# A change to a kernel

A Trainium2 kernel in raw Bass. Each change is traced through the code before it is run; then its result is given, and at the end why.

## The inputs

From the reference program:

~~~python
D_MODEL = 1024
BATCH = 1
SEQ = 256
DEPTH = 1
PLE_DIM = 256
HEAD_DIM = 64
FOX_HEADS = 8
RWKV_HEADS = 8
FOX_WIDTH = FOX_HEADS * HEAD_DIM
RWKV_WIDTH = RWKV_HEADS * HEAD_DIM
MIX_WIDTH = FOX_WIDTH + RWKV_WIDTH
Q_BLOCK = 128
DECAY_LORA = 64
ICLR_LORA = 64
GATE_LORA = 128
FOX_IN = 4 * FOX_WIDTH + FOX_HEADS
RWKV_IN = 3 * RWKV_WIDTH + DECAY_LORA + ICLR_LORA + GATE_LORA
IN_WIDTH = FOX_IN + RWKV_IN
FOX_SPLIT_IDX = (FOX_WIDTH, 2 * FOX_WIDTH, 3 * FOX_WIDTH, 4 * FOX_WIDTH)
RWKV_SPLIT_IDX = (RWKV_WIDTH, 2 * RWKV_WIDTH, 3 * RWKV_WIDTH,
                  3 * RWKV_WIDTH + DECAY_LORA, 3 * RWKV_WIDTH + DECAY_LORA + ICLR_LORA)
N_EXPERTS = 32
TOP_K = 4
EXPERT_FF = 1024
SWIGLU_LIMIT = 7.0
SWIGLU_ALPHA = 1.702
MOE_BLOCK = 256
NORM_EPS = 1e-6
GN_EPS = 64e-5
kernel_name = "fox_rwkv7_hybrid_moe_ple_block"
~~~

The reference program's inputs, by name, type and shape:

~~~text
x: float32 [1, 256, 1024]
p: float32 [1, 1, 256, 256]
mix_norm: float32 [1, 1024]
w_in: float32 [1, 1024, 3848]
fox_f_bias: float32 [1, 8]
fox_q_norm: float32 [1, 64]
fox_k_norm: float32 [1, 64]
rwkv_mu: float32 [1, 1792]
rwkv_w0: float32 [1, 512]
rwkv_w2: float32 [1, 64, 512]
rwkv_a0: float32 [1, 512]
rwkv_a2: float32 [1, 64, 512]
rwkv_g2: float32 [1, 128, 512]
rwkv_k_k: float32 [1, 512]
rwkv_k_a: float32 [1, 512]
rwkv_r_k: float32 [1, 8, 64]
rwkv_ln_w: float32 [1, 512]
rwkv_ln_b: float32 [1, 512]
w_out: float32 [1, 1024, 1024]
moe_norm: float32 [1, 1024]
w_router: float32 [1, 1024, 32]
b_router: float32 [1, 32]
w_gu: float32 [1, 32, 1024, 2048]
b_gu: float32 [1, 32, 2048]
w_down: float32 [1, 32, 1024, 1024]
b_down: float32 [1, 32, 1024]
ple_norm: float32 [1, 1024]
w_ple_gate: float32 [1, 1024, 1024]
w_ple_proj: float32 [1, 256, 1024]
final_norm: float32 [1024]
~~~

## The kernel

This version passes the check below. Parts that the changes do not touch are left out, as marked.

~~~python
from contextlib import ExitStack
import concourse.bass as bass
from concourse import mybir
F32 = mybir.dt.float32
F16 = mybir.dt.float16
I32 = mybir.dt.int32
ALU = mybir.AluOpType
ACT = mybir.ActivationFunctionType
AX = mybir.AxisListType
P = 128
D = 1024
SEQ = 256
# ... lines 13 to 15 left out
HD = 64
NHEAD = 8
NJ = NHEAD * HD // P
CH = 64
NC = SEQ // CH
NE = 32
# ... lines 22 to 31 left out
NITEM = NE + SEQ * TOPK // SLOTS
# ... lines 33 to 36 left out
PLACE = (8, 9, 0, 1, 2, 10, 3, 6, 11, 7, 4, 5, 12, 13, 14)
# ... lines 38 to 42 left out
Z_PIECE = [0] * 2 + [1] * 4 + [2] * 4 + [3] * 4 + [4] * 4 + [5] * 4 + [6] * 4
NZ = len(Z_PIECE)
N_SHIFT = 14
Z_DONE = [2, 6, 10, 14, 18, 22, 26, NZ + 3]
def layout(spec):
    at, out = 0, {}
    for name, n in spec:
        out[name] = (at, at + n)
        at += n
    return out, at
CONST, NCONST = layout([("blk", P), ("inclT", CH), ("strictT", CH), ("m0", CH)]
                       + [(f"m{k}T", CH) for k in range(6)]
                       + [("eye", CH), ("causal", P), ("reset", SEQ), ("tri", P), ("ones", SEQ),
                          ("iota_s", 2 * SLOTS), ("delta", NHEAD), ("iota_i", IW), ("thr", 1), ("eval", P),
                          ("far", P)])
PARAM, NPARAM = layout([("mix", KD), ("moe", KD), ("ple", KD), ("mu", N_SHIFT), ("w0", NJ), ("a0", NJ), ("k_k", NJ),
                        ("k_a", NJ), ("r_k", NJ), ("ln_w", NJ), ("ln_b", NJ), ("qn", 1), ("kn", 1), ("fb", 1), ("ident", P)])
# ... lines 60 to 82 stand in the diff
    mixv += ON_VECTOR.get(kind, [])
    mixa += ON_SCALAR.get(kind, [])
# ... lines 85 to 92 stand in the diff
        mixv += [f"mx{n}"]
        mixa += [f"p{n}"]
    elif kind == "pt":
        mixv += [f"pr{n}"]
        mixa += [f"pt{n}"]
    elif kind == "o":
        mixv += [f"o{n}"]
    elif kind == "u":
        mixv += [f"u{n}"]
    elif kind == "d":
        mixv += [f"s{n}"]
    elif kind in ("x", "y"):
        mixa += [f"{kind}{n}"]
DVE_STEPS = (["init", "hn0", "hn1"] + [f"hT{k}" for k in range(0, KD, 2)]
             + [f"sh{n}" for n in range(6)] + ["ksq", "scan"] + [f"sh{n}" for n in range(6, 10)] + ["kmax", "kk", "bprod"]
             + [f"sh{n}" for n in range(10, 14)] + ["tildes"]
             + mixv + ["wr", "cent", "vsq", "mix", "xo00", "xo01", "half0", "T00", "xo10", "half1", "T01", "xo11",
# ... lines 110 to 116 stand in the diff
        def sb(name, shape, dt=F32):
            return ctx.enter_context(nc.sbuf_tensor(name, shape, dt))
        def sem(name):
            return ctx.enter_context(nc.semaphore(name))
        PS = ctx.enter_context(nc.psum_tensor("PS", [P, 8, 512], F32))
        PSF = PS[:, :, :].rearrange("p b n -> p (b n)")
        ring = sb("ring", [P, NSLOT, KD * PW])
        con = sb("con", [P, NCONST])
        prm = sb("prm", [P, NPARAM])
        xq = sb("xq", [P, TB * D])
        hT = sb("hT", [P, KD, SEQ])
        B = sb("B", [P, 15, D])
        FG = sb("FG", [P, NJ, SEQ])
# ... lines 130 to 132 left out
        lora = sb("lora", [P, 2 * FOXW])
# ... lines 134 to 136 left out
        S = sb("S", [P, 2, NJ * HD])
        XU = sb("XU", [P, 2, NJ * HD])
# ... lines 139 to 141 left out
        EI = sb("EI", [1, 64], I32)
# ... lines 143 to 151 left out
        def flat(i):
            return B[:, PLACE[i], :]
        def b4(i):
            return flat(i).rearrange("p (j t) -> p j t", j=NJ)
        def b16(i):
            return flat(i).rearrange("p (g c) -> p g c", g=NJ * NC)
        def bank(b, w=512):
            return PS[:, b, 0:w]
        def banks16(b):
            return PSF[:, b * 512:b * 512 + 1024].rearrange("p (g c) -> p g c", g=16)
        def two(b):
            return PSF[:, b * 512:b * 512 + 1024]
# ... lines 164 to 167 left out
        AR = B[:, PLACE[10]:PLACE[10] + 2, :].rearrange("p a n -> p (a n)").rearrange("p (g s c) -> p g s c", g=16, s=2)
        rzf = rz[:, :, :].rearrange("p a b -> p (a b)")[:, 0:1024]
        att = [a[:, 0:768].rearrange("p (h n) -> p h n", h=2) for a in (rzf, lora)]
        attT = flat(1)[:, 0:768]
# ... lines 172 to 179 left out
        wproj1 = LZ[:, :, :].rearrange("p a b -> p (a b)"), lora[:, 0:PW]
        pTt = XU[:, :, :].rearrange("p a n -> p (a n)").rearrange("p (k t) -> p k t", k=2)
# ... lines 182 to 186 left out
        def z_bank(n):
            return 2 if n == NZ + 2 else n % 4
# ... lines 189 to 195 left out
        LG = S[:, 1, 0:72].rearrange("p (b e) -> p b e", b=TB)
        LGR = S[:, 1, 72:144].rearrange("p (b e) -> p b e", b=TB)
        TOP = S[:, 1, 144:160].rearrange("p (b n) -> p b n", b=TB)
        CK = LZ[:, :, :].rearrange("p a b -> p (a b)")[:, 0:3 * P]
        SCORES = (6, 0, 6, 0)
        STATE_X, STATE_U, STATE_D, STATE_Y = (4 * 512 + SEQ * n for n in (0, 1, 0, 2))
        R = S[:, 0, :].rearrange("p (s e) -> p s e", e=NE)
        RR = aT.rearrange("p (s e) -> p s e", e=NE)
        RRT, GRT = lora[:, 0:SEQ], lora[:, SEQ:2 * SEQ]
        SEL4 = lora[:, 2 * SEQ:3 * SEQ].rearrange("p (b n) -> p b n", b=TB)
        OH = lora[:, 768:768 + IW]
        EF = lora[:, 848:848 + IW]
# ... lines 208 to 222 left out
        s_dve = sem("vector_steps_done")
        s_act = sem("scalar_steps_done")
# ... lines 225 to 249 left out
        dve_at, act_at = value(DVE_STEPS), value(ACT_STEPS)
# ... lines 251 to 257 left out
        tables = {"dve": (DVE_STEPS, s_dve), "act": (ACT_STEPS, s_act), "pe": (PE_STEPS, s_pe),
# ... lines 259 to 267 left out
        def _(sp):
# ... lines 269 to 273 left out
            for n in range(NSLOT):
                piece(n, t[f"wz{n}"], ZP[n][1])
                if n == 1:
                    sp.dma_start(con[:, :], t["con"]).then_inc(s_in, 16)
                    sp.dma_start(lora[:, :], t["lora"]).then_inc(s_aux, 16)
# ... lines 279 to 283 left out
            def after(n):
                sp.wait_ge(s_pe, pe_at[f"z{n}"])
            after(1)
            piece(6, t["wz6"], PW)
            after(5)
            piece(7, t["wz7"], PW)
            after(9)
            first_item(2)
            after(13)
            first_item(3)
            after(17)
# ... lines 295 to 301 stand in the diff
            sp.wait_ge(s_pe, pe_at[f"sc{NPAIR - 1}"])
            sp.dma_start(xq[:, :], t["x"]).then_inc(s_x2, 16)
            sp.wait_ge(s_pe, pe_at[f"y{NC - 1}"])
            for a in range(2):
                sp.dma_start(extra[a], t["we"][1, 3 + a]).then_inc(s_odd[a], 16)
            sp.wait_ge(s_dve, dve_at[f"o{NPAIR - 1}"])
            sp.dma_start(bT, t["bT"]).then_inc(s_bt, 16)
            sp.wait_ge(s_pe, pe_at["var"])
            sp.dma_start(bdn, t["bdn"]).then_inc(s_bd, 16)
            sp.dma_start(pTt.rearrange("p k t -> p (k t)"), t["pT"]).then_inc(s_ple, 16)
            sp.wait_ge(s_dve, dve_at["mix"])
# ... lines 313 to 329 left out
            pairs = sp.value_load(EI[0:1, NITEM + 2:NITEM + 3], min_val=NE // 2 - 2, max_val=NITEM // 2 - 2)
            last_pair = pairs + 1
# ... lines 332 to 352 left out
            with sp.Fori(EARLY, pairs) as p:
# ... lines 354 to 372 left out
        def _(pe):
            def fin(mm, name):
                finish(mm, "pe", name)
            blk = c_("blk")
            pe.wait_ge(s_prm, 16)
            for b in range(TB):
                pe.wait_ge(s_x[b], 16)
                pe.wait_ge(s_dve, dve_at[f"hn{b}"])
                for k in range(KD):
                    mm = pe.matmul(PS[:, k, b * P:(b + 1) * P], xs[:, b, k * P:(k + 1) * P], scale_x[b], start=True, stop=True)
                    if b == TB - 1:
                        fin(mm, f"hT{k}")
            pe.wait_ge(s_act, act_at[f"hT{KD - 1}"])
            pe.wait_ge(s_dve, dve_at[f"hT{KD - 2}"])
            def z(n, halves=(0, 1)):
                if n >= 4 and 0 in halves:
# ... lines 389 to 397 stand in the diff
                    pe.wait_ge(s_slot[piece % NSLOT], 16 * (piece // NSLOT + 1))
                if n == NZ:
                    pe.wait_ge(s_aux, 64)
                width = ZP[piece][1]
                w = ring[:, piece % NSLOT, 0:KD * width].rearrange("p (k c) -> p k c", k=KD)
                at = (n - Z_PIECE.index(piece)) * P if n < NZ else 0
                for k in range(4 * halves[0], 4 * halves[-1] + 4):
                    flags = dict(start=(k == 0), stop=(k == KD - 1))
                    if n < NZ:
                        mm = pe.matmul(bank(z_bank(n), SEQ), w[:, k, at:at + P], hT[:, k, :], **flags)
                    elif n == NZ:
                        mm = pe.matmul(PS[0:NHEAD, z_bank(n), 0:SEQ], wff[:, k, :], hT[:, k, :], **flags)
                    else:
                        b = n - NZ - 1
# ... lines 412 to 414 left out
            def sums(b0, src, name):
                for j in range(NJ):
                    mm = pe.matmul(PS[:, b0 + j // 2, (j % 2) * SEQ:(j % 2 + 1) * SEQ], blk, src[:, j, :],
# ... lines 418 to 421 left out
            pe.wait_ge(s_act, act_at["lz"])
            pe.wait_ge(s_aux, 64)
            for j in range(NJ):
                cols = slice((j % 2) * SEQ, (j % 2 + 1) * SEQ)
                pe.matmul(PS[:, 4 + j // 2, cols], lora[0:64, j * P:(j + 1) * P], LZ[0:64, 0, :], start=True, stop=True)
                mm = pe.matmul(PS[:, 6 + j // 2, cols], lora[64:P, j * P:(j + 1) * P], LZ[64:P, 0, :],
# ... lines 428 to 431 left out
            pe.wait_ge(s_act, act_at["swaa"])
            for j in range(NJ):
                mm = pe.matmul(PS[:, 4 + j // 2, (j % 2) * SEQ:(j % 2 + 1) * SEQ],
                               lora[:, FOXW + j * P:FOXW + (j + 1) * P], LZ[:, 1, :], start=True, stop=True)
# ... lines 436 to 438 left out
            sums(6, b4(7), "ssk")
            def half(h2):
                return slice(64 * h2, 64 * h2 + 64)
            def per_head(*products, n=CH):
                for g in range(16):
                    for b0, lhs, rhs, turned in products:
                        for h2 in range(2):
                            f = PSF[half(h2 ^ turned), b0 * 512 + g * n:b0 * 512 + (g + 1) * n]
                            mm = pe.matmul(f, lhs(half(h2), g), rhs(half(h2), g), start=True, stop=True)
                return mm
            def eye(rows, g):
                return prm[rows, PARAM["ident"][0] + rows.start:PARAM["ident"][0] + rows.stop]
# ... lines 451 to 502 stand in the diff
                    pe.wait_ge(s_dve, dve_at[f"tt{k - 1}"])
                    fin(per_head((4, blocks(4), blocks(14), 0)), f"tt{k}")
            def heads(kind, j):
                both = [(2 * j + h2, slice(64 * h2, 64 * h2 + 64)) for h2 in range(2)]
                if kind == "sc":
                    b0 = SCORES[j]
                    if j == 0:
                        pe.wait_ge(s_dve, dve_at["fc"])
# ... lines 511 to 518 stand in the diff
                        pe.matmul(PS[:, b0 + h2, 0:3 * P], con[r, a:a + 1].to_broadcast([8, P]), CK[r, :],
                                  start=True, stop=False, skip_group_check=True)
                    for b in range(TB):
                        for h2, (h, rows) in enumerate(both):
                            n = (b + 1) * P
                            mm = pe.matmul(PS[:, b0 + h2, b * P:b * P + n], QT[rows, j, b * P:(b + 1) * P], KT[rows, j, 0:n],
                                           start=False, stop=True, skip_group_check=True)
                elif kind == "pt":
                    pe.wait_ge(s_dve, dve_at[f"pr{j}"])
                    if j == 0:
                        pe.wait_ge(s_act, act_at[f"z{NZ + 1}"])
                        pe.wait_ge(s_act, act_at[f"z{NZ + 2}"])
                    else:
                        pe.wait_ge(s_dve, dve_at[f"o{j - 1}"])
                    for h2 in range(2):
                        for i in range(3):
                            a = 3 * h2 + i
                            mm = pe.transpose(PSF[:, 1024 + a * P:1024 + (a + 1) * P], att[j % 2][:, h2, i * P:(i + 1) * P], ident)
                else:
                    pe.wait_ge(s_act, act_at[f"pt{j}"])
                    for b, i in ((0, 0), (1, 1), (1, 2)):
                        for h2, (h, rows) in enumerate(both):
                            a = (3 * h2 + i) * P
                            mm = pe.matmul(PS[rows, 3, SEQ + b * P:SEQ + (b + 1) * P], FV[:, max(0, i - 1), h * HD:(h + 1) * HD],
# ... lines 543 to 555 stand in the diff
                    return lambda rows, g, j: b16(i)[rows, g, :]
                def of(x, s):
                    return lambda rows, g, j: x[rows, s, j * 64:(j + 1) * 64]
                def ar_(s):
                    return lambda rows, g, j: AR[rows, g, s, :]
                if kind == "x":
                    if c == 0:
# ... lines 563 to 572 stand in the diff
                else:
                    pe.wait_ge(s_dve, dve_at[f"u{c}"])
                    if c:
                        pe.wait_ge(s_act, act_at[f"y{c - 1}"])
                    mm = both(STATE_Y, [(of(S, c % 2), ar_(1)), (of(XU, 1), blk_(12)), (blk_(3), blk_(13))])
                fin(mm, f"{kind}{c}")
            for kind, n in MIX_ORDER:
                if kind == "zh":
                    z(n, halves=(0,))
                elif kind == "z":
                    z(n, halves=(1,) if ("zh", n) in MIX_ORDER else (0, 1))
                elif kind in ("q", "t", "tt"):
                    level(kind, n)
                elif kind in ("sc", "pt", "o"):
# ... lines 587 to 598 left out
            pe.wait_ge(s_act, act_at[f"y{NC - 1}"])
# ... lines 600 to 609 left out
            def x_transposes(b, q):
# ... lines 611 to 614 left out
                fin(mm, f"T{b}{q}")
# ... lines 616 to 631 left out
            pe.wait_ge(s_act, act_at["T10"])
            logits(1, fox)
            pe.wait_ge(s_act, act_at["T11"])
# ... lines 635 to 655 left out
            def overflow_rows():
                pe.wait_ge(s_act, act_at["pp2"])
# ... lines 658 to 670 left out
            def overflow_tables():
                pe.wait_ge(s_dve, dve_at["oh"])
                pe.wait_ge(s_act, act_at["grT"])
# ... lines 674 to 681 left out
            def start_sums():
                pe.wait_ge(s_bd, 16)
                for b in range(TB):
                    for q in range(2):
                        rows = slice(NE * (2 * q + b), NE * (2 * q + b) + NE)
                        pe.matmul(bank(2 * q + b), GRT[rows, b * P:(b + 1) * P], bdn[rows, q * 512:(q + 1) * 512],
# ... lines 688 to 700 left out
            def scatter():
                for b in range(TB):
                    for q in range(2):
                        rows = slice(64 * q, 64 * q + 64)
                        mm = pe.matmul(bank(2 * q + b), GTs[rows, b * P:(b + 1) * P], ysb[rows, :],
                                       start=False, stop=False, skip_group_check=True)
                mm.then_inc(s_scat, 1)
            def scatter_last():
                for b in range(TB):
                    for q in range(2):
                        rows = slice(64 * q, 64 * q + 64)
                        mm = pe.matmul(bank(2 * q + b), GTs[rows, b * P:(b + 1) * P], ysb[rows, :],
                                       start=False, stop=False, skip_group_check=True)
                    finish(mm, "tpe", f"s{b}")
            def product(i, odd, q, bank_, lhs, first):
# ... lines 716 to 723 left out
                for k in range(4):
                    for h in range(2):
                        mm = pe.matmul(PS[64 * h:64 * h + 64, bank_, :], lhs(4 * (q % 2) + k), w[:, k, h, :],
                                       start=(first and k == 0), stop=(q % 2 == 1 and k == 3))
                mm.then_inc(s_used, 1)
            def half_of(T):
                return lambda k: T[:, k % 4 * P + k // 4 * SLOTS:k % 4 * P + k // 4 * SLOTS + SLOTS]
# ... lines 731 to 780 left out
            pairs = pe.value_load(EI[0:1, NITEM + 2:NITEM + 3], min_val=NE // 2 - 2, max_val=NITEM // 2 - 2)
            last_pair = pairs + 1
            with pe.Fori(0, pairs) as p:
# ... lines 784 to 821 left out
        def _(act):
# ... lines 823 to 827 left out
            def fin(ins, name):
                finish(ins, "act", name)
            def pe_done(name):
                act.wait_ge(s_pe, pe_at[name])
# ... lines 832 to 837 left out
            for b in range(TB):
# ... lines 839 to 841 left out
                act.wait_ge(s_act, act_at[f"ssq{b}"])
# ... lines 843 to 845 left out
            for k in range(1, KD, 2):
                pe_done(f"hT{k}")
                fin(act.activation(hT[:, k, :], bank(k, SEQ), ACT.Copy, scale=p_("mix", k)), f"hT{k}")
            def z(n):
                pe_done(f"z{n}")
                if n < N_SHIFT:
                    if n >= 4:
                        act.wait_ge(s_dve, dve_at[f"sh{n - 4}"])
                    fin(act.activation(rz[:, n % 4, 1:SEQ + 1], bank(n % 4, SEQ), ACT.Copy), f"z{n}")
                elif n < 18:
                    fin(act.activation(QT[:, n - 14, :], bank(n % 4, SEQ), ACT.Copy), f"z{n}")
                elif n < 22:
                    fin(act.activation(KT[:, n - 18, :], bank(n % 4, SEQ), ACT.Copy), f"z{n}")
                elif n < NZ:
                    fin(act.activation(FG[:, n - 22, :], bank(n % 4, SEQ), ACT.Copy), f"z{n}")
                elif n == NZ:
                    fin(act.activation(tmp8[:, 0, :], PS[0:NHEAD, z_bank(n), 0:SEQ], ACT.Identity,
                                       bias=p_("fb")[0:NHEAD, :]), f"z{n}")
                else:
                    act.wait_ge(s_dve, dve_at["fc"])
                    fin(act.activation(FV[:, n - NZ - 1, :], bank(z_bank(n)), ACT.Copy, scale=0.5), f"z{n}")
# ... lines 867 to 872 left out
            pe_done("uwua")
            for j in range(NJ):
                cols = slice((j % 2) * SEQ, (j % 2 + 1) * SEQ)
                act.activation(b4(3)[:, j, :], PS[:, 4 + j // 2, cols], ACT.Sigmoid, bias=p_("w0", j))
                ins = act.activation(b4(4)[:, j, :], PS[:, 6 + j // 2, cols], ACT.Sigmoid, bias=p_("a0", j))
            fin(ins, "swaa")
            for n in range(7, 10):
                z(n)
            act.wait_ge(s_dve, dve_at["kmax"])
            link(act.activation(flat(7), flat(7), ACT.Ln, scale=2.0 ** 30))
            fin(act.activation(flat(7), flat(7), ACT.Exp, scale=-0.5, bias=epsc[:, 2:3]), "nk")
            act.wait_ge(s_dve, dve_at["scan"])
            act.activation(flat(3), flat(3), ACT.Exp, scale=-DECAY)
            act.activation(flat(9), flat(8), ACT.Exp, scale=-DECAY)
            fin(act.activation(flat(8), flat(8), ACT.Exp, scale=DECAY), "exps")
            pe_done("g")
# ... lines 889 to 897 stand in the diff
            for kind, n in MIX_ORDER:
                if kind == "z":
                    z(n)
                elif kind == "ffe":
                    act.wait_ge(s_dve, dve_at["ffabs"])
                    act.preload_act_table_set("exp_and_others")
                    fin(act.activation(tmp8[:, 1, :], tmp8[:, 1, :], ACT.Exp, scale=-1.0), "ffe")
# ... lines 905 to 916 stand in the diff
                elif kind in ("qexp", "kexp"):
                    act.preload_act_table_set("exp_and_others")
                    act.wait_ge(s_act, act_at[f"{kind[0]}ln"])
                    fin(act.activation(rzf, rzf, ACT.Exp, scale=-0.5), f"{kind[0]}rs")
# ... lines 921 to 926 stand in the diff
                    for h2 in range(2):
                        act.activation(att[n % 2][:, h2, 0:P], PS[:, b0 + h2, 0:P], ACT.Exp,
                                       bias=col[:, m + h2:m + h2 + 1], accum_out=col[:, m + 4 + h2:m + 5 + h2])
                        ins = act.activation(att[n % 2][:, h2, P:3 * P], PS[:, b0 + h2, P:3 * P], ACT.Exp,
                                             bias=col[:, m + 2 + h2:m + 3 + h2], accum_out=col[:, m + 6 + h2:m + 7 + h2])
                    fin(ins, f"p{n}")
                elif kind == "pt":
                    pe_done(f"pt{n}")
                    if n:
                        pe_done(f"o{n - 1}")
                    fin(act.activation(attT, PSF[:, 1024:1024 + 6 * P], ACT.Copy), f"pt{n}")
                elif kind == "x":
                    pe_done(f"x{n}")
                    fin(act.activation(XU[:, 0, :], PSF[:, STATE_X:STATE_X + SEQ], ACT.Copy), f"x{n}")
                elif kind == "y":
                    pe_done(f"y{n}")
                    fin(act.activation(b4(8)[:, :, n * CH:(n + 1) * CH],
                                       PSF[:, STATE_Y:STATE_Y + SEQ].rearrange("p (j t) -> p j t", j=NJ), ACT.Copy), f"y{n}")
            act.preload_act_table_set("natural_log_exp_and_others")
            pe_done("var")
            fin(rsqrt(flat(1), two(6), epsc[:, 1:2]), "gsd")
# ... lines 948 to 952 left out
            def turned(b, q):
                pe_done(f"T{b}{q}")
                fin(act.activation(h2T[:, 4 * q:4 * q + 4, b * P:(b + 1) * P],
                                   bank(4 + 2 * b + q).rearrange("p (k t) -> p k t", k=4), ACT.Copy), f"T{b}{q}")
            def rms(b):
                act.wait_ge(s_dve, dve_at[f"half{b}"])
                act.wait_ge(s_act, act_at[f"sq{b}1"])
# ... lines 960 to 964 left out
            turned(1, 0)
            squares_x(1, 1)
            turned(1, 1)
# ... lines 968 to 972 left out
            def projected(b):
                pe_done(f"pp{2 * b}")
                fin(act.activation(PP[:, b, 0:PW], bank(2 + b), ACT.Copy), f"pp{2 * b}")
            def gathered(n):
                act.wait_ge(s_gath, n)
                act.activation(Xg, bank(6), ACT.Copy).then_inc(s_xg, 1)
            projected(0)
            act.wait_ge(s_act, act_at["pp0"])
# ... lines 981 to 983 left out
            pe_done("grT")
            fin(act.activation(GRT, PS[:, 3, 0:SEQ], ACT.Copy), "grT")
            def item(i, last=False):
# ... lines 987 to 989 left out
                act.activation(aT, bank(7), ACT.Copy).then_inc(s_aT, 1)
# ... lines 991 to 993 left out
                act.activation(ysb, bank(4), ACT.Copy).then_inc(s_ysb, 1)
# ... lines 995 to 1002 left out
            def square(name, n, src, at):
                fin_t(act.activation(junk[:, at:at + src.shape[-1]], src, ACT.Square, accum_out=col[:, n:n + 1]), name)
            def transposed(b):
                act.wait_ge(s_tpe, tpe_at[f"t{b}1"])
                for k in range(4, KD):
                    ins = act.activation(hT[:, k, b * P:(b + 1) * P], PS[:, 5, (k - 4) * P:(k - 3) * P], ACT.Copy,
# ... lines 1009 to 1017 left out
            def gated(g, b, c0, c1, bank_, at):
                act.wait_ge(s_tpe, tpe_at[f"gate{g}"])
                fin_t(act.activation(gate[:, b * D + c0:b * D + c1], PS[:, bank_, at:at + c1 - c0],
# ... lines 1021 to 1053 left out
            fin_t(act.activation(xs[:, 1, 0:PW], xs[:, 1, 0:PW], ACT.Copy, scale=col[:, 15:16]), "out10")
            fin_t(act.activation(xs[:, 0, PW:D], xs[:, 0, PW:D], ACT.Copy, scale=col[:, 14:15]), "out01")
        @block.vector
        def _(v):
# ... lines 1058 to 1062 left out
            def fin(ins, name):
                finish(ins, "dve", name)
                v.wait_ge(s_dve, dve_at[name])
            def pe_done(name):
                v.wait_ge(s_pe, pe_at[name])
            def act_done(name):
                v.wait_ge(s_act, act_at[name])
            def tt(o, a, b, op):
                return v.tensor_tensor(o, a, b, op)
            def bc(name, g=16):
                return c_(name).unsqueeze(1).to_broadcast([P, g, CH])
# ... lines 1074 to 1077 left out
            fin(v.memset(S[:, :, :], 0.0), "init")
# ... lines 1079 to 1082 left out
            for k in range(0, KD, 2):
                pe_done(f"hT{k}")
# ... lines 1085 to 1096 left out
            fin(tt(flat(7), flat(6), flat(6), ALU.mult), "ksq")
# ... lines 1098 to 1102 left out
            fin(tt(flat(3), flat(8), flat(3), ALU.subtract), "scan")
            for n in range(6, 10):
                shift(n)
            pe_done("ssk")
            fin(v.tensor_scalar(flat(7), two(6), 1e-24, None, ALU.max), "kmax")
            act_done("nk")
            fin(tt(flat(6), flat(6), flat(7), ALU.mult), "kk")
# ... lines 1110 to 1112 left out
            link(v.scalar_tensor_tensor(out=flat(1), in0=flat(10), scalar=1.0, in1=flat(1),
# ... lines 1114 to 1121 left out
            tt(AR[:, :, 1, :], b16(0), b16(9), ALU.mult)
            v.scalar_tensor_tensor(out=AR[:, :, 0, :], in0=b16(6), scalar=-1.0, in1=b16(3),
                                   op0=ALU.mult, op1=ALU.mult)
            v.tensor_copy(WC[:, :].unsqueeze(2), b16(9)[:, :, CH - 1:CH])
            tt(flat(1), flat(1), flat(8), ALU.mult)
            link(tt(flat(4), flat(4), flat(6), ALU.mult))
            link(tt(flat(4), flat(4), flat(8), ALU.mult))
            pe_done("bn")
            fin(tt(flat(0), two(6), flat(2), ALU.mult), "tildes")
            def blocks4():
                return PSF[:, 2048:4096].rearrange("p (g s c) -> p g s c", g=16, s=2)
            def normalise(off, name, scale, step):
                link(tt(xq[:, off:off + D], xq[:, off:off + D], rzf, ALU.mult))
                fin(v.tensor_scalar(xq[:, off:off + D], xq[:, off:off + D], p_(name), scale, ALU.mult, ALU.mult), step)
# ... lines 1136 to 1142 stand in the diff
                    link(v.tensor_scalar(tmp8[:, 1, :], tmp8[:, 0, :], -1.0, None, ALU.mult))
                    link(tt(tmp8[:, 1, :], tmp8[:, 0, :], tmp8[:, 1, :], ALU.max))
                    fin(v.tensor_scalar(tmp8[:, 2, :], tmp8[:, 0, :], 0.0, None, ALU.min), "ffabs")
                elif kind == "qsq":
                    act_done("z17")
                    fin(tt(rzf, xq[:, 0:D], xq[:, 0:D], ALU.mult), "qsq")
                elif kind == "fc":
                    act_done("ffl")
                    link(tt(tmp8[:, 0, :], tmp8[:, 1, :], tmp8[:, 2, :], ALU.subtract))
                    link(v.tensor_tensor_scan(CK[0:8, P:3 * P], c_("ones")[0:8, :], tmp8[:, 0, :], 0.0, ALU.mult, ALU.add))
                    link(v.tensor_copy(CK[0:8, 0:P], CK[0:8, P:2 * P]))
                    fin(v.tensor_copy(CK[64:72, :], CK[0:8, :]), "fc")
                elif kind == "qn":
                    act_done("qrs")
                    normalise(0, "qn", HD ** -0.5, "qn")
                    fin(tt(rzf, xq[:, D:2 * D], xq[:, D:2 * D], ALU.mult), "ksqf")
                elif kind == "kn":
                    act_done("krs")
# ... lines 1161 to 1172 stand in the diff
                    link(tt(b16(14), banks16(6), bc("m0T"), ALU.mult))
# ... lines 1174 to 1181 stand in the diff
                        fin(tt(flat(8), two(6), flat(8), ALU.add), f"t{n}")
                    fin(tt(flat(14), two(4), flat(14), ALU.add), f"tt{n}")
                elif kind == "sc":
                    pe_done(f"sc{n}")
                    b0, m = SCORES[n], 16 * (n % 2)
                    both = PS[:, b0:b0 + 2, 0:3 * P]
                    diagonal = both.rearrange("p h (s n) -> p h s n", s=3)[:, :, 0:3:2, :]
                    link(tt(diagonal, diagonal, c_("causal").unsqueeze(1).unsqueeze(1).to_broadcast([P, 2, 2, P]), ALU.add))
                    v.tensor_reduce(col[:, m:m + 2], both[:, :, 0:P], AX.X, ALU.max, negate=True)
                    fin(v.tensor_reduce(col[:, m + 2:m + 4], both[:, :, P:3 * P], AX.X, ALU.max, negate=True), f"mx{n}")
                elif kind == "pt":
                    act_done(f"p{n}")
# ... lines 1194 to 1198 left out
                elif kind == "o":
                    pe_done(f"o{n}")
                    act_done("fg")
                    fin(v.scalar_tensor_tensor(out=mixT[:, n, :], in0=FG[:, n, :], scalar=1.0, in1=PS[:, 3, SEQ:2 * SEQ],
                                               op0=ALU.add, op1=ALU.mult), f"o{n}")
                elif kind == "u":
                    pe_done(f"u{n}")
                    fin(v.tensor_copy(XU[:, 1, :], PSF[:, STATE_U:STATE_U + SEQ]), f"u{n}")
                elif kind == "d":
                    pe_done(f"d{n}")
                    if n:
                        pe_done(f"y{n - 1}")
                    link(tt(S[:, (n + 1) % 2, :], PSF[:, STATE_D:STATE_D + SEQ], S[:, n % 2, :], ALU.add))
                    nxt = S[:, (n + 1) % 2, :].rearrange("p (j n) -> p j n", j=NJ)
# ... lines 1213 to 1217 left out
            pe_done("mean")
            v.memset(LG[:, :, NE:36], PAD)
            fin(v.scalar_tensor_tensor(out=flat(8), in0=two(4), scalar=-1.0 / HD, in1=flat(8),
                                       op0=ALU.mult, op1=ALU.add), "cent")
            fin(tt(flat(1), flat(8), flat(8), ALU.mult), "vsq")
            act_done("gsd")
            link(tt(flat(8), flat(8), flat(1), ALU.mult))
# ... lines 1225 to 1227 left out
            link(tt(flat(8), flat(8), flat(0), ALU.add))
            fin(tt(mixT[:, NJ:2 * NJ, :], b4(8), b4(5), ALU.mult), "mix")
            v.wait_ge(s_x2, 16)
            def add_mix(b, q):
                pe_done(f"xo{b}{q}")
                dst = xs[:, b, q * 512:(q + 1) * 512]
                fin(tt(dst, bank(2 * q + b), dst, ALU.add), f"xo{b}{q}")
            def turned(b, q):
                pe_done(f"T{b}{q}")
                fin(v.tensor_copy(h2T[:, 4 * q:4 * q + 4, b * P:(b + 1) * P],
                                  bank(4 + 2 * b + q).rearrange("p (k t) -> p k t", k=4)), f"T{b}{q}")
            def half_mean(b):
                act_done(f"sq{b}0")
                fin(v.tensor_scalar(col[:, 6 + b:7 + b], col[:, 2 * b:2 * b + 1], 1.0 / D, EPS, ALU.mult, ALU.add), f"half{b}")
            SEL, EX, RT = R[:, 2:4, :], R[:, 4:6, :], R[:, 6:8, :]
            def choose(b):
                act_done(f"rx{b}")
                pe_done(f"lg{b}")
# ... lines 1246 to 1254 left out
            turned(0, 0)
            add_mix(1, 0)
            half_mean(1)
            turned(0, 1)
# ... lines 1259 to 1261 left out
            def tab(T, i, b):
                return T[:, i, b:b + 1] if isinstance(i, int) else T[:, bass.ds(i, 1), b]
# ... lines 1264 to 1278 left out
            pe_done("rank")
# ... lines 1280 to 1305 left out
            def overflow_places():
                pe_done("rrT")
                fin(v.tensor_copy(RRT, PS[:, 2, 0:SEQ]), "rrT")
                pe_done("count")
                fin(v.tensor_scalar(col[:, 20:21], PS[:, 5, 0:1], c_("thr"), None, ALU.is_gt), "valid")
            def overflow_one_hot():
                pe_done("pos")
                link(v.tensor_copy(col[:, 21:22], PS[:, 0, 0:1]))
                link(v.tensor_scalar(OH, c_("iota_i"), col[:, 21:22], col[:, 20:21], ALU.is_equal, ALU.mult))
                fin(v.tensor_reduce(col[:, 21:22], OH[:, 0:IW - 1].rearrange("p (n two) -> p n two", two=2)[:, :, 0],
                                    AX.X, ALU.add), "oh")
            def overflow_tables():
                pe_done("ei")
# ... lines 1319 to 1380 left out
            for b in range(TB):
                v.wait_ge(s_tact, tact_at[f"sq{b}0"])
                fin_t(v.tensor_scalar(col[:, 12 + b:13 + b], col[:, 2 * b:2 * b + 1], 1.0 / D, EPS, ALU.mult, ALU.add), f"half{b}")
# ... lines 1384 to 1418 left out
def constants(np):
# ... lines 1420 to 1423 left out
    s, t = (p % CH), np.arange(CH)[None, :]
    put("blk", p // HD == f // HD)
    put("inclT", s <= t)
    put("strictT", s < t)
    for k in range(6):
        put(f"m{k}T", ((s ^ t) >> k == 1) & (t > s))
    put("m0", ((s ^ t) == 1) & (s > t))
    put("eye", s == t)
    put("causal", np.where(f <= p, 0.0, -1e30))
    put("reset", np.broadcast_to(np.arange(SEQ)[None, :] % CH != 0, (P, SEQ)))
# ... lines 1434 to 1444 left out
def kernel(**inputs):
# ... lines 1446 to 1452 left out
    def cols(w):
        return w.reshape(-1, P).T
# ... lines 1455 to 1459 left out
    for name, w in [("mix", cols(a["mix_norm"][0])), ("moe", cols(a["moe_norm"][0])), ("ple", cols(a["ple_norm"][0])),
                    ("mu", cols(np.concatenate([L_, K_, R_, V_]))),
                    ("w0", cols(a["rwkv_w0"][0])), ("a0", cols(a["rwkv_a0"][0])), ("k_k", cols(a["rwkv_k_k"][0])),
                    ("k_a", cols(a["rwkv_k_a"][0])), ("r_k", cols(a["rwkv_r_k"][0].reshape(-1))),
                    ("ln_w", cols(a["rwkv_ln_w"][0])), ("ln_b", cols(a["rwkv_ln_b"][0])),
                    ("qn", np.tile(a["fox_q_norm"][0], 2)[:, None]), ("kn", np.tile(a["fox_k_norm"][0], 2)[:, None])]:
        prm[:, PARAM[name][0]:PARAM[name][1]] = w
    prm[0:NHEAD, PARAM["fb"][0]] = a["fox_f_bias"][0]
    prm[:, PARAM["ident"][0]:PARAM["ident"][1]] = np.eye(P)
    w_in = a["w_in"][0]
    host = {"x": chunks(a["x"][0]), "con": constants(np), "prm": prm,
            "lora": np.concatenate([np.concatenate([a["rwkv_w2"][0], a["rwkv_a2"][0]], 0), a["rwkv_g2"][0]], 1),
            "wff": chunks(w_in[:, 4 * FOXW:4 * FOXW + NHEAD]), "wr": chunks(a["w_router"][0]),
            "brt": rep(a["b_router"]), "gfin": rep(a["final_norm"]),
            "pT": chunks(a["p"][0, 0].T), "wproj": np.stack([chunks(a["w_ple_proj"][0][:, q * PW:(q + 1) * PW]) for q in range(2)]),
# ... lines 1475 to 1493 left out
~~~

## The check

Each version is built for the chip and then run in the instruction-level simulator with its race detector on. The run must end, and the outputs must be finite and agree with the reference within bounds. A version can fail by a data race, a semaphore race, a deadlock, NaN or inf, wrong values, a read of memory that it has not written, or a refusal by the build. The simulator fills memory that was never written with NaN and refuses most reads of bytes that still belong to an earlier tile.

## Change 1, to the kernel above

~~~diff
--- before.py
+++ after.py
@@ -60,23 +60,23 @@
 NPAIR = NHEAD // 2
 LEVELS = range(1, 6)
 ASIDE = ("zh", "qsq", "ffa", "fc", "qn", "kn", "ffe", "qexp", "kexp", "fg")
-MIX_ORDER = [("z", 18), ("bp", 0), ("z", 19), ("kp", 0), ("z", 20), ("ma", 0), ("z", 21), ("mk", 0),
-             ("z", 22), ("aa", 0), ("z", 26), ("zh", 23), ("q", 1), ("z", 23), ("qsq", 0), ("ffa", 0), ("ffe", 0),
-             ("t", 1), ("fc", 0), ("qss", 0), ("q", 2), ("qexp", 0), ("zh", 24), ("t", 2), ("qn", 0),
-             ("z", 24), ("q", 3), ("zh", 25), ("t", 3), ("kss", 0), ("q", 4), ("kexp", 0), ("z", 25), ("fg", 0),
-             ("t", 4), ("kn", 0), ("zh", 27), ("q", 5), ("z", 27), ("tt", 5), ("zh", 28), ("z", 28)]
-MIX_ORDER += [("x", 0), ("sc", 0), ("u", 0), ("sc", 1), ("d", 0), ("y", 0)]
+MIX_ORDER = [("z", 18), ("bp", 0), ("z", 19), ("ma", 0), ("z", 20), ("aa", 0), ("z", 21), ("z", 22),
+             ("q", 1), ("z", 26), ("qsq", 0), ("ffa", 0), ("ffe", 0), ("t", 1), ("fc", 0), ("qss", 0),
+             ("q", 2), ("qexp", 0), ("zh", 24), ("t", 2), ("qn", 0), ("z", 24), ("q", 3), ("zh", 25), ("t", 3), ("z", 25),
+             ("q", 4), ("kss", 0), ("kexp", 0), ("t", 4), ("kn", 0), ("zh", 23), ("q", 5), ("z", 23), ("fg", 0), ("tt", 5),
+             ("zh", 27), ("z", 27)]
+MIX_ORDER += [("x", 0), ("sc", 0), ("u", 0), ("sc", 1), ("d", 0), ("zh", 28), ("z", 28), ("y", 0)]
 for _c in range(1, NC):
     MIX_ORDER += [("x", _c), ("pt", _c - 1), ("u", _c), ("o", _c - 1)] + [("sc", _c + 1), ("d", _c)] * (_c < NC - 1) + [("y", _c)]
 MIX_ORDER += [("pt", NPAIR - 1), ("o", NPAIR - 1)]
 PE_STEPS = ([f"hT{k}" for k in range(KD)] + ["z0", "z1"] + [f"z{n}" for n in range(2, 7)] + ["uwua"]
-            + [f"z{n}" for n in range(7, 10)] + ["g", "ssk"] + [f"z{n}" for n in range(10, 16)] + ["vp0", "z16", "z17", "bn"])
+            + [f"z{n}" for n in range(7, 10)] + ["g", "ssk"] + [f"z{n}" for n in range(10, 18)] + ["bn"])
 PE_STEPS += [f"{kind}{n}" for kind, n in MIX_ORDER if kind not in ASIDE]
 PE_STEPS += ["mean", "var", "xo00", "xo01", "T00", "xo10", "T01", "xo11", "T10", "lg0", "T11", "lg1", "pp0", "rank", "pp2",
              "rrT", "grT", "count", "pos", "ri", "gi", "ei"]
-ON_VECTOR = {"ma": ["at"], "mk": ["mk"], "aa": ["aa", "mq1"], "qsq": ["qsq"], "ffa": ["ffabs"], "fc": ["fc"],
+ON_VECTOR = {"ma": ["at"], "aa": ["aa", "mq1"], "qsq": ["qsq"], "ffa": ["ffabs"], "fc": ["fc"],
              "qn": ["qn", "ksqf"], "kn": ["kn"]}
-ON_SCALAR = {"bp": ["bp"], "kp": ["kp"], "qss": ["qln"], "kss": ["kln"], "qexp": ["qrs"], "kexp": ["krs"],
+ON_SCALAR = {"bp": ["bp"], "qss": ["qln"], "kss": ["kln"], "qexp": ["qrs"], "kexp": ["krs"],
              "ffe": ["ffe", "ffl"], "fg": ["fg"]}
 mixv, mixa = [], []
 for kind, n in MIX_ORDER:
@@ -85,8 +85,8 @@
     if kind == "z":
         mixa += [f"z{n}"]
     elif kind == "q":
-        mixv += [f"mq{n + 1}"] * (n < 5)
-        mixa += [f"q{n}"]
+        mixv += [f"mq{n + 1}"] * (n < 5) + {3: ["mks"], 5: ["mki"]}.get(n, [])
+        mixa += [f"q{n}"] + {1: ["kp"], 2: ["vp"]}.get(n, [])
     elif kind in ("t", "tt"):
         mixv += [f"t{n}"] * (kind == "t") + [f"tt{n}"]
     elif kind == "sc":
@@ -110,7 +110,7 @@
                        "sel0", "sel1", "rt", "top", "gr", "rr", "rrT", "valid", "oh", "tabs"])
 ACT_STEPS = (["ssq0", "rstd0", "ssq1", "rstd1"] + [f"hT{k}" for k in range(1, KD, 2)]
              + [f"z{n}" for n in range(6)] + ["lz", "z6", "swaa"] + [f"z{n}" for n in range(7, 10)] + ["nk", "exps", "g"]
-             + [f"z{n}" for n in range(10, 18)] + ["vp"] + mixa
+             + [f"z{n}" for n in range(10, 18)] + mixa
              + ["gsd", "sq00", "sq01", "rx0", "sq10", "T10", "sq11", "T11", "rx1", "lex", "pp0", "pp2", "grT"])
 def fox_rwkv7_moe_ple(nc, t, out):
     with ExitStack() as ctx:
@@ -295,7 +295,7 @@
             sp.dma_start(ring[:, 4, :], t["wo"][0]).then_inc(s_slot[4], 16)
             after(21)
             sp.dma_start(ring[:, 5, :], t["wo"][1]).then_inc(s_slot[5], 16)
-            after(25)
+            after(23)
             first_item(0)
             after(NZ + 2)
             first_item(1)
@@ -389,9 +389,11 @@
                     pe.wait_ge(s_act, act_at[f"z{n - 4}"])
                     if n in (NZ - 2, NZ - 1):
                         pe.wait_ge(s_act, act_at["qln"])
+                    elif n == NZ - 3:
+                        pe.wait_ge(s_act, act_at["kln"])
                     elif n > NZ:
                         pe.wait_ge(s_act, act_at["kln"])
-                        pe.wait_ge(s_act, act_at[f"z{NZ}"])
+                        pe.wait_ge(s_act, act_at[f"z{NZ - 3}"])
                 piece = Z_PIECE[n] if n < NZ else 7
                 first = n >= NZ or n == 0 or Z_PIECE[n - 1] != piece
                 if first and n != NZ:
@@ -451,52 +453,57 @@
             def blocks(i):
                 return lambda rows, g: b16(i)[rows, g, :]
             for n in range(10, 18):
-                if n == 16:
-                    pe.wait_ge(s_dve, dve_at["sh13"])
-                    pe.wait_ge(s_act, act_at["g"])
-                    fin(per_head((4, blocks(2), eye, 0)), "vp0")
                 z(n)
             pe.wait_ge(s_dve, dve_at["bprod"])
             pe.wait_ge(s_act, act_at["nk"])
             sums(6, b4(7), "bn")
-            def ar(rows, g):
-                return AR[rows, g, :, :].rearrange("p s c -> p (s c)")
+            def ar(s):
+                return lambda rows, g: AR[rows, g, s, :]
+            def masked(rows, g):
+                return lora[rows, g * CH:(g + 1) * CH]
             def matrices(kind):
                 if kind == "bp":
                     pe.wait_ge(s_dve, dve_at["tildes"])
                     fin(per_head((6, blocks(4), eye, 0)), "bp0")
-                elif kind == "kp":
-                    pe.wait_ge(s_act, act_at["vp"])
-                    fin(per_head((4, blocks(1), eye, 0)), "kp0")
                 elif kind == "ma":
-                    pe.wait_ge(s_act, act_at["kp"])
-                    fin(per_head((4, blocks(4), ar, 0), n=2 * CH), "ma0")
-                elif kind == "mk":
+                    pe.wait_ge(s_act, act_at["g"])
+                    pe.wait_ge(s_act, act_at["bp"])
+                    fin(per_head((4, blocks(4), ar(0), 1), (6, blocks(4), ar(1), 0)), "ma0")
+                elif kind == "aa":
                     pe.wait_ge(s_dve, dve_at["at"])
-                    fin(per_head((4, blocks(1), ar, 0), n=2 * CH), "mk0")
-                elif kind == "aa":
-                    pe.wait_ge(s_dve, dve_at["mk"])
-                    def a0(rows, g):
-                        return AR[rows, g, 0, :]
-                    fin(per_head((4, a0, blocks(4), 0), (6, blocks(4), a0, 1)), "aa0")
+                    fin(per_head((4, ar(0), blocks(4), 1), (6, blocks(4), ar(0), 0)), "aa0")
                 elif kind == "qss":
                     pe.wait_ge(s_dve, dve_at["qsq"])
                     pe.wait_ge(s_act, act_at["z21"])
                     sums(0, rzf.rearrange("p (j t) -> p j t", j=NJ), "qss0")
                 elif kind == "kss":
                     pe.wait_ge(s_dve, dve_at["ksqf"])
-                    pe.wait_ge(s_act, act_at[f"z{NZ}"])
-                    pe.wait_ge(s_act, act_at["z23"])
+                    pe.wait_ge(s_dve, dve_at["mks"])
                     sums(2, rzf.rearrange("p (j t) -> p j t", j=NJ), "kss0")
             def level(kind, k):
                 if kind == "q":
                     pe.wait_ge(s_dve, dve_at[f"mq{k}"])
                     if k > 1:
                         pe.wait_ge(s_dve, dve_at[f"t{k - 1}"])
-                    fin(per_head((6, blocks(1), blocks(8), 1)), f"q{k}")
+                    beside = ()
+                    if k == 1:
+                        beside = ((4, blocks(1), eye, 0),)
+                    elif k == 2:
+                        pe.wait_ge(s_act, act_at[f"z{NZ}"])
+                        beside = ((2, blocks(2), eye, 0),)
+                    elif k == 3:
+                        pe.wait_ge(s_act, act_at["vp"])
+                        beside = ((2, blocks(1), ar(0), 0),)
+                    elif k == 5:
+                        pe.wait_ge(s_act, act_at[f"z{NZ - 1}"])
+                        beside = ((0, blocks(1), ar(1), 0),)
+                    fin(per_head((6, masked, blocks(8), 1), *beside), f"q{k}")
                 elif kind == "t":
                     pe.wait_ge(s_act, act_at[f"q{k}"])
-                    pe.wait_ge(s_dve, dve_at[f"tt{k - 1}" if k > 1 else "aa"])
+                    if k > 1:
+                        pe.wait_ge(s_dve, dve_at[f"tt{k - 1}"])
+                    else:
+                        pe.wait_ge(s_act, act_at["kp"])
                     fin(per_head((6, blocks(14), blocks(4), 1), (4, blocks(4), blocks(14), 0)), f"t{k}")
                 else:
                     pe.wait_ge(s_act, act_at[f"q{k}"])
@@ -511,8 +518,7 @@
                         pe.wait_ge(s_dve, dve_at["kn"])
                         pe.wait_ge(s_act, act_at["q5"])
                     elif j == 1:
-                        pe.wait_ge(s_act, act_at[f"z{NZ - 2}"])
-                        pe.wait_ge(s_act, act_at[f"z{NZ - 1}"])
+                        pe.wait_ge(s_dve, dve_at["mki"])
                     for h2, (h, rows) in enumerate(both):
                         r = slice(rows.start, rows.start + 8)
                         a = CONST["delta"][0] + h
@@ -543,13 +549,13 @@
                                            attT[:, a:a + P], start=(i < 2), stop=(i != 1))
                 fin(mm, f"{kind}{j}")
             def state(kind, c):
-                def both(at, pairs, turned=0):
+                def both(at, pairs):
                     for j in range(NJ):
                         g = j * NC + c
                         for i, (lhs, rhs) in enumerate(pairs):
                             for h2 in range(2):
                                 rows = half(h2)
-                                mm = pe.matmul(PSF[half(h2 ^ turned), at + j * 64:at + (j + 1) * 64], lhs(rows, g, j), rhs(rows, g, j),
+                                mm = pe.matmul(PSF[rows, at + j * 64:at + (j + 1) * 64], lhs(rows, g, j), rhs(rows, g, j),
                                                start=(i == 0), stop=(i == len(pairs) - 1))
                     return mm
                 def blk_(i):
@@ -563,10 +569,10 @@
                         pe.wait_ge(s_dve, dve_at[f"tt{max(LEVELS)}"])
                     else:
                         pe.wait_ge(s_dve, dve_at[f"s{c - 1}"])
-                    mm = both(STATE_X, [(ar_(0), of(S, c % 2)), (blk_(2), blk_(3))], turned=1)
+                    mm = both(STATE_X, [(ar_(0), of(S, c % 2)), (blk_(2), blk_(3))])
                 elif kind == "u":
                     pe.wait_ge(s_act, act_at[f"x{c}"])
-                    mm = both(STATE_U, [(blk_(14), of(XU, 0))], turned=1)
+                    mm = both(STATE_U, [(blk_(14), of(XU, 0))])
                 elif kind == "d":
                     pe.wait_ge(s_dve, dve_at[f"u{c}"])
                     mm = both(STATE_D, [(blk_(6), of(XU, 1)), (blk_(7), blk_(3))])
@@ -889,9 +895,6 @@
             fin(act.activation(flat(5), two(4), ACT.Copy), "g")
             for n in range(10, 18):
                 z(n)
-            act.wait_ge(s_dve, dve_at["tildes"])
-            pe_done("vp0")
-            fin(act.activation(flat(3), two(4), ACT.Copy), "vp")
             def rsqrt(dst, src, eps_col):
                 link(act.activation(dst, src, ACT.Ln, bias=eps_col, scale=1.0 / HD))
                 return act.activation(dst, dst, ACT.Exp, scale=-0.5)
@@ -905,12 +908,11 @@
                     act.wait_ge(s_act, act_at["ffe"])
                     fin(act.activation(tmp8[:, 1, :], tmp8[:, 1, :], ACT.Ln, bias=1.0), "ffl")
                 elif kind == "fg":
-                    act.wait_ge(s_act, act_at[f"z{NZ - 1}"])
+                    act.wait_ge(s_act, act_at[f"z{NZ - 3}"])
                     fin(act.activation(FG[:, :, :], FG[:, :, :], ACT.Tanh, scale=0.5), "fg")
-                elif kind in ("bp", "kp"):
-                    i, b0 = {"bp": (6, 6), "kp": (7, 4)}[kind]
-                    pe_done(f"{kind}0")
-                    fin(act.activation(flat(i), two(b0), ACT.Copy), kind)
+                elif kind == "bp":
+                    pe_done("bp0")
+                    fin(act.activation(flat(6), two(6), ACT.Copy), "bp")
                 elif kind in ("qss", "kss"):
                     pe_done(f"{kind}0")
                     fin(act.activation(rzf, two(0 if kind == "qss" else 2), ACT.Ln, bias=eps, scale=1.0 / HD), f"{kind[0]}ln")
@@ -921,6 +923,10 @@
                 elif kind == "q":
                     pe_done(f"q{n}")
                     fin(act.activation(flat(4), two(6), ACT.Copy), f"q{n}")
+                    if n == 1:
+                        fin(act.activation(flat(7), two(4), ACT.Copy), "kp")
+                    elif n == 2:
+                        fin(act.activation(flat(3), two(2), ACT.Copy), "vp")
                 elif kind == "sc":
                     act.wait_ge(s_dve, dve_at[f"mx{n}"])
                     b0, m = SCORES[n], 16 * (n % 2)
@@ -1136,7 +1142,7 @@
             def mask_level(k):
                 if k > 1:
                     pe_done(f"q{k - 1}")
-                fin(tt(b16(1), b16(9), bc(f"m{k}T"), ALU.mult), f"mq{k}")
+                fin(tt(lora[:, :].rearrange("p (g c) -> p g c", g=16), b16(9), bc(f"m{k}T"), ALU.mult), f"mq{k}")
             for kind, n in MIX_ORDER:
                 if kind == "ffa":
                     act_done(f"z{NZ}")
@@ -1161,12 +1167,8 @@
                     normalise(D, "kn", 1.0, "kn")
                 elif kind == "ma":
                     pe_done("ma0")
-                    tt(b16(9), blocks4()[:, :, 0, :], bc("strictT"), ALU.mult)
-                    fin(tt(b16(12), blocks4()[:, :, 1, :], bc("inclT"), ALU.mult), "at")
-                elif kind == "mk":
-                    pe_done("mk0")
-                    tt(b16(2), blocks4()[:, :, 0, :], bc("strictT"), ALU.mult)
-                    fin(tt(b16(13), blocks4()[:, :, 1, :], bc("inclT"), ALU.mult), "mk")
+                    tt(b16(9), banks16(4), bc("strictT"), ALU.mult)
+                    fin(tt(b16(12), banks16(6), bc("inclT"), ALU.mult), "at")
                 elif kind == "aa":
                     pe_done("aa0")
                     tt(b16(8), banks16(4), bc("m0"), ALU.mult)
@@ -1174,8 +1176,14 @@
                     tt(b16(8), b16(8), bc("eye"), ALU.add)
                     fin(tt(b16(14), b16(14), bc("eye"), ALU.add), "aa")
                     mask_level(1)
-                elif kind == "q" and n < 5:
-                    mask_level(n + 1)
+                elif kind == "q":
+                    if n < 5:
+                        mask_level(n + 1)
+                    if n == 3:
+                        fin(tt(b16(2), banks16(2), bc("strictT"), ALU.mult), "mks")
+                    elif n == 5:
+                        pe_done("q5")
+                        fin(tt(b16(13), banks16(0), bc("inclT"), ALU.mult), "mki")
                 elif kind in ("t", "tt"):
                     pe_done(f"{kind}{n}")
                     if kind == "t":
~~~

### Trace

1. The hunks in order.
 - MIX_ORDER and step tables: "kp" and "mk" go; z steps move, among them z23, z26 and z28; `PE_STEPS` loses vp0. The q kinds gain vector steps mks and mki and scalar steps kp and vp.
 - ACT_STEPS: the early "vp" goes.
 - sp: `after(25)` becomes `after(23)`.
 - PE z(): z23 waits kln; z27 and z28 wait act z23.
 - PE matrices and levels: masked factor in `lora`, side products in banks 4, 2, 2 and 0, turned flags swapped.
 - sc1: waits mki.
 - state: `turned` removed from x and u.
 - ACT: vp block removed, kp and vp copies placed after q1 and q2.
 - DVE: mask target `lora`; "ma" reads banks 4 and 6; mks and mki added.

2. Do the step tables match the issue order?
 - PE before the mix issues z10 to z17, then bn, as listed. After it come z18, bp0, z19, ma0, z20, aa0, z21, z22, q1, z26, t1, qss0, q2, t2, z24, q3, t3, z25, q4, kss0, t4, q5, z23, tt5, z27, x0, sc0, u0, sc1, d0, z28, y0.
 - ACT from the generator: z18, bp, z19 to z22, q1, kp, z26, ffe, ffl, qln, q2, vp, qrs, z24, q3, z25, q4, kln, krs, q5, z23, fg, z27, x0, p0, p1, z28, y0. The loop emits kp after q1 and vp after q2, in that order.
 - DVE: at, aa, mq1, mq2, qsq, ffabs, t1, tt1, fc, mq3, t2, tt2, qn, ksqf, mq4, mks, t3, tt3, mq5, t4, tt4, kn, mki, tt5. At n=3 `mask_level(4)` precedes mks, matching the list. The tables agree.

3. Ring slots. Piece 6 holds z22 to z25, now issued 22, 24, 25, 23. Is any read of piece 6 still to come when sp passes `after(23)`? z23 is the last of the four, so no. `first` is true at z22, which is still first, so the slot wait stands. z28 remains the last piece 7 reader, and `after(NZ + 2)` follows it.

4. Split accumulations. `first_mm` clears a whole bank per quadrant, as the Trainium skill's PSUM page states, so no start in the same bank and quadrants may fall between a zh and its z.
 - zh24 (bank 0) to z24: only t2, banks 4 to 7.
 - zh25 (bank 1) to z25: t3, banks 4 to 7.
 - zh23 (bank 3) to z23: q5, banks 6, 7, 0 and 1 (16·64 columns = 1024 from column 0).
 - zh27 and zh28 are followed directly by their second halves.
 None is disturbed.

5. Banks 4 to 7.
 - ma0 writes 4,5 and 6,7. The last readers are act g and act bp, and both are waited for.
 - aa0 waits `at`, which read both pairs.
 - q1 writes 6,7 and 4,5 after mq1, which is beyond aa, the reader of aa0.
 - t1 writes 4,5 and 6,7. The new wait is act kp, which exceeds q1, so both copies are finished. The dropped "aa" wait is implied by mq1.
 - q2 waits t1 for banks 6,7, and t2 waits tt1 for banks 4,5 and act q2 for 6,7. This closes.

6. Banks 2 and 3.
 - z26 (bank 2) waits act z22. The q2 side product waits act z26, which is beyond z19 and z22.
 - q3's waits act vp, the copy of q2's output.
 - kss waits mks, the reader of q3's.
 - z23 waits kln, the reader of kss.
 - z27 (bank 3) waits act z23; z28 (bank 2) waits kln.
 - pt0 starts at column 1024 and waits act z27 and z28.
 Every writer follows the last reader.

7. Banks 0 and 1.
 - qss waits act z21. z24 and z25 wait qln.
 - q5's side product waits act z25, whose count exceeds z24.
 - sc1 drops the z24 and z25 waits and takes mki. mki itself did `pe_done("q5")`, and q5 waited act z25. Ordered.

8. `lora` as mask buffer: 1024 columns as 16 groups of 64. Could the write of mq1 meet PE reads of the gate weights? DVE has passed `pe_done("aa0")`, later than uwua and g on PE. Matmuls complete in program order by the skill's tensor engine page. mq{k+1} waits q{k}, so the reader of the old mask is finished. p1 writes `att[1]`, also in `lora`, after mx1, which waits sc1, after q5. No overlap.

9. B slices.
 - flat(1) now keeps the k factor through q5. Its next printed writer is `attT` at pt0, after q5.
 - flat(2) is overwritten by mks after pe q3, while its reader was q2.
 - flat(3) is written by vp after pe q2. q2 follows the wait on tildes, so DVE reads of the decay have ended; the removed act wait on tildes is covered.
 - flat(7) is written by kp after pe q1, beyond bn, its reader.
 - flat(4) is overwritten by q1's copy after ma0 and aa0.
 The first reads of flat(3) and flat(7) on PE are in x0 and d0. PE has waited act vp at q3 and act kp at t1, both earlier. b16(2) and b16(13) are complete by tt5, which x0 waits for.

10. Halves. Does every product meet its operands on the same 64 partitions?
 - For a head in half h, b16(9) (strict A transposed) is now in half 1-h, b16(12) in h, b16(8) in 1-h and b16(14) in h.
 - q: masked and b16(8), both 1-h, turned 1, so flat(4) is in h.
 - t to banks 6,7: b16(14) and b16(4), both h, turned 1, so 1-h, added to b16(8). t to 4,5: both h, unturned, so h, added to b16(14).
 - x: AR, S, b16(2) and b16(3) all in h, output h. u: b16(14) and XU in h, output h. y and d read h only.
 The orientation survives: bank 4 of aa0 is AR transposed times b (row t), masked m0; bank 6 is its transpose. The masks depend on p % 64, so either half serves.
 The result equals the old algebra, with the swap moved from b16(14) to b16(8).

11. Side products against the removed ones: blocks(1) with eye gives kp; blocks(2) with eye gives vp; blocks(1) with ar(0), masked strictT, goes to b16(2); blocks(1) with ar(1), masked inclT, goes to b16(13). Same products, masks and destinations as before. Per bank, the two halves write disjoint quadrants.

12. Cycles?
 - PE q2 needs act z26 and dve t1. Act z26 needs only pe z26, issued before t1.
 - ffe needs ffabs, which needs act z26 and mq2, hence pe q1.
 - kss needs mks, needing pe q3. q3 needs act vp, needing pe q2.
 - zh23 needs kln, needing kss0, issued earlier.
 - q5 needs z25 on act, which follows q3 there; z25 is issued on PE before q4.
 - z27 needs act z23, behind q5 on act, and both have already issued on PE.
 - z28 needs z24, kln and z23. Act reaches z28 after p1, which needs mx1 and so sc1, issued before z28.
 All waits point backwards.

13. `fg` reads all of FG. Act waits its own z23, the last of the four FG writers in the new order. FV[:, 1] is written later than before, but its first use, o0, follows pt0, which waits act z28. The buffer behind FV is in left-out lines, so no alias can be tested there.

14. Weighing. No printed line gives a fault. The riskiest new access is q5's side product into banks 0 and 1, followed by sc1 in the same banks. It closes with `pe.wait_ge(s_act, act_at[f"z{NZ - 1}"])` before and `pe.wait_ge(s_dve, dve_at["mki"])` after. The swapped halves close in step 10. The forecast is a pass, with the remaining doubt in unseen aliases.

Verdict before the run: it passes the check (chance of passing: 88 in 100).

### Result

The version passed the check. It also gave the right result on a Trainium2 chip.

## Why change 1 passed

A near version failed with a data race:

~~~text
RaceCondition: Single-core race (core 0)
READ(FG) without proper synchronization with prior op WRITE(FG) which is Activation instruction #67, but this READ is only synchronized with Activation instructions through #64.
Prior Instruction I-2879 : ACT Activation wait:S[tensor_steps_done]>=53 out=[dt.float32@FG_set+256:[[1024, 128], [1, 256]]] in=[dt.float32@PS_set+1536:[[4096, 128], [1, 256]], 0, 1, 0] func=ActivationFunctionType.Copy  update:S[scalar_steps_done]++1
[cut]
~~~

From that version to this one:

~~~diff
--- before.py
+++ after.py
@@ -909,5 +909,5 @@
                     fin(act.activation(tmp8[:, 1, :], tmp8[:, 1, :], ACT.Ln, bias=1.0), "ffl")
                 elif kind == "fg":
-                    act.wait_ge(s_act, act_at[f"z{NZ - 1}"])
+                    act.wait_ge(s_act, act_at[f"z{NZ - 3}"])
                     fin(act.activation(FG[:, :, :], FG[:, :, :], ACT.Tanh, scale=0.5), "fg")
                 elif kind == "bp":
~~~

The place easiest to break is the in-place Tanh over all of `FG`. Its four slices are written by `FG[:, n - 22, :]` for n = 22 to 25. In the new order the scalar engine writes them as z22, z24, z25, z23, so z23 is last. NZ is 26, so `act.wait_ge(s_act, act_at[f"z{NZ - 3}"])` waits for z23.

The near version waited on `z{NZ - 1}`, which is z25. Its message names the write to `FG_set+256`, which is `FG[:, 1, :]`, from PSUM offset 1536, bank 3: this is z23. The wait `S[tensor_steps_done]>=53` agrees, since z23 is the 53rd entry of the tensor steps. The unsynchronized READ is the Tanh. Instruction #67 is z23; #64 is likely kln, the `Ln` activation that `kexp` waits for, after z25.

The rule comes from the message: a read after a write on the scalar engine needs a completion wait or an explicit drain. The Trainium skill's Vector engine page supports it: a stale read is measured there for a ScalarE accumulator output used as the next operation's `scale`, and the compiler treats same-engine read-after-write as needing a semaphore. The near version on the chip is not run.

The trace in hindsight. The forecast was right. Step 13 decided the place that the near version broke: `fg` reads all of `FG`, and z23 is "the last of the four FG writers in the new order". Step 2 supplied that order, and recounting its lists gives the same result. Step 14 ranked q5's side product as the riskiest access; it closes, but the wait before the Tanh was the point shown to fail. Step 13 left a doubt on the buffer behind `FV`, whose lines are left out; the simulator pass finds no race there, and the right result on the chip agrees for that run.

To carry over. When a reorder changes which producer of a buffer runs last, recompute each wait that stands for all of them, including a wait on the reader's own engine before an in-place operation.
